# A change to a kernel

A Trainium2 kernel in Tile for eight cores. Each change is traced through the code before it is run; then its result is given, and at the end why.

## The inputs

From the reference program:

~~~python
D_MODEL = 1024
BATCH = 1
SEQ = 2048
DEPTH = 1
CHUNK = 64
CONV_CH = 512
CONV_HEADS = 8
CONV_WIDTH = 31
SSM_CH = 512
SSM_GROUP_CH = 16
SSM_GROUPS = SSM_CH // SSM_GROUP_CH
SSM_STATE = 64
D_MIX = CONV_CH + SSM_CH
D_IN = 2 * CONV_CH + SSM_CH
N_EXPERTS = 64
TOP_K = 8
N_ROUTE_GROUPS = 8
TOPK_ROUTE_GROUPS = 4
D_EXPERT = 256
ROUTED_SCALE = 2.5
MOE_BLOCK = 128
NORM_EPS = 1e-6
kernel_name = 'hymba_conformer_s5_moe_block'
_drawn_inputs = setup_float32
def setup_float32(seed: int = 0) -> dict:
    key = jax.random.key(0)
    ks = iter(jax.random.split(key, 40))
    f32 = jnp.float32
    def nrm(shape, scale):
        return jax.random.normal(next(ks), shape, f32) * scale
    def gain(shape):
        return 1.0 + nrm(shape, 0.05)
    L = DEPTH
    G, P, H = SSM_GROUPS, SSM_STATE, SSM_GROUP_CH
    inp = {}
    inp['x'] = nrm((BATCH, SEQ, D_MODEL), 1.0)
    inp['c'] = nrm((BATCH, D_MODEL), 1.0)
    inp['w_ada'] = nrm((L, D_MODEL, 6 * D_MODEL), D_MODEL ** -0.5)
    inp['b_ada'] = nrm((L, 6 * D_MODEL), 0.02)
    inp['g_pre_mix'] = gain((L, D_MODEL))
    inp['g_post_mix'] = gain((L, D_MODEL))
    inp['w_in'] = nrm((L, D_MODEL, D_IN), D_MODEL ** -0.5)
    inp['conv_w'] = nrm((L, CONV_WIDTH, 1, CONV_CH), CONV_WIDTH ** -0.5)
    inp['conv_b'] = nrm((L, CONV_CH), 0.02)
    inp['conv_ln_g'] = gain((L, CONV_CH))
    inp['conv_ln_b'] = nrm((L, CONV_CH), 0.02)
    inp['ssm_a_re'] = -0.5 + nrm((L, G, P), 0.01)
    inp['ssm_a_im'] = jnp.broadcast_to(jnp.pi * jnp.arange(P, dtype=f32), (L, G, P)) + nrm((L, G, P), 0.01)
    inp['ssm_log_dt'] = jax.random.uniform(next(ks), (L, G), f32, minval=math.log(0.001), maxval=math.log(0.1))
    inp['ssm_b_re'] = nrm((L, G, P, H), (2 * H) ** -0.5)
    inp['ssm_b_im'] = nrm((L, G, P, H), (2 * H) ** -0.5)
    inp['ssm_c_re'] = nrm((L, G, H, P), (2 * P) ** -0.5)
    inp['ssm_c_im'] = nrm((L, G, H, P), (2 * P) ** -0.5)
    inp['ssm_d'] = nrm((L, SSM_CH), 1.0)
    inp['ssm_w_glu'] = nrm((L, SSM_CH, SSM_CH), SSM_CH ** -0.5)
    inp['ssm_b_glu'] = nrm((L, SSM_CH), 0.02)
    inp['g_out_conv'] = gain((L, CONV_CH))
    inp['g_out_ssm'] = gain((L, SSM_CH))
    inp['w_out'] = nrm((L, D_MIX, D_MODEL), D_MIX ** -0.5)
    inp['g_pre_ffn'] = gain((L, D_MODEL))
    inp['g_post_ffn'] = gain((L, D_MODEL))
    inp['w_router'] = nrm((L, D_MODEL, N_EXPERTS), D_MODEL ** -0.5)
    inp['b_router'] = nrm((L, N_EXPERTS), 0.01)
    inp['we_gate'] = nrm((L, N_EXPERTS, D_MODEL, D_EXPERT), D_MODEL ** -0.5)
    inp['we_up'] = nrm((L, N_EXPERTS, D_MODEL, D_EXPERT), D_MODEL ** -0.5)
    inp['we_down'] = nrm((L, N_EXPERTS, D_EXPERT, D_MODEL), D_EXPERT ** -0.5)
    inp['ws_gate'] = nrm((L, D_MODEL, D_EXPERT), D_MODEL ** -0.5)
    inp['ws_up'] = nrm((L, D_MODEL, D_EXPERT), D_MODEL ** -0.5)
    inp['ws_down'] = nrm((L, D_EXPERT, D_MODEL), D_EXPERT ** -0.5)
    return inp
def setup_float32(seed=0):
    import zlib
    import numpy as np
    out = dict(_drawn_inputs(seed))
    spreads = {}
    factors = {'ssm_a_re': 5.791, 'ssm_b_glu': 2.85}
    for name, (base, spread) in spreads.items():
        noise = np.random.default_rng([zlib.crc32(name.encode()), seed]).standard_normal(out[name].shape)
        drawn = base * np.exp(spread * noise) if base else spread * noise
        out[name] = __import__('jax').numpy.asarray(drawn.astype(out[name].dtype))
    for name, factor in factors.items():
        out[name] = (out[name] * factor).astype(out[name].dtype)
    return out
def setup_inputs():
    return {k: jnp.asarray(v).astype(jnp.bfloat16) for k, v in setup_float32(0).items()}
~~~

## The kernel

This version passes the check below. Parts that the changes do not touch are left out, as marked.

~~~python
import math
import numpy as np
from concourse import bass, mybir
from concourse.libnrt import PhysicalAddress, get_dma_mask_from_physical, logical_to_physical_core_id
F32 = mybir.dt.float32
F16 = mybir.dt.float16
BF = mybir.dt.bfloat16
I32 = mybir.dt.int32
ACT = mybir.ActivationFunctionType
ALU = mybir.AluOpType
AX = mybir.AxisListType
ALL8 = [list(range(8))]
# ... lines 13 to 24 left out
        "ssm_c_im": (None, CORES, None, None),
        "ssm_d": (None, CORES),
    }
class Mem:
    def __init__(self, pool, cap):
        self.pool, self.cap, self.used, self.slots, self.ph, self.n = pool, cap, [], {}, (0, 0), 0
        self.top = 0
    def place(self, size, ph):
# ... lines 33 to 40 stand in the diff
        for o, z, p in sorted(u for u in self.used if u[2][0] <= ph[1] and ph[0] <= u[2][1]):
            if o - off >= size:
                break
            off = max(off, o + z)
# ... lines 45 to 51 stand in the diff
        size = int(np.prod(shape[1:])) * (4 if dt in (F32, I32) else 2)
        size = -(-size // 32) * 32
        ph = ph or self.ph
        key = tag or name
        if key not in self.slots:
            self.slots[key] = ([self.place(size, ph) for _ in range(bufs)], size, [0])
        offs, sz, cnt = self.slots[key]
        assert size <= sz, key
        off = offs[cnt[0] % len(offs)]
        cnt[0] += 1
        self.n += 1
        return self.pool.tile(shape, dt, name="%s_%d" % (name, self.n), offset=off)
class View:
    def __init__(self, mem):
        self.mem, self.ph = mem, (0, 2)
    def tile(self, shape, dt, name, ph=None, tag=None, bufs=1):
        return self.mem.tile(shape, dt, name, ph or self.ph, tag, bufs)
def make_consts(nc, pool):
# ... lines 70 to 84 left out
    c["last"] = nc.vector.tensor_copy(sel8[:], ident[0:8, 0:8].unsqueeze(2).to_broadcast([8, 8, 128]))
# ... lines 86 to 90 left out
    c.update(ones=ones, ident=ident, ident16=ident16, identb=identb, ones16=ones16, mean16=mean16)
    return c
def kernel(tc, ins, outs):
    nc = tc.nc
    pid = nc.partition_id()
    V, S, G, T = nc.vector, nc.scalar, nc.gpsimd, nc.tensor
    with tc.sbuf_pool(name="sb", bufs=1) as sb, \
            tc.psum_pool(name="ps", bufs=1) as ps, \
            tc.tile_pool(name="dr", bufs=1, space=bass.MemoryType.DRAM) as dr:
        keep = Mem(sb, 192 * 1024)
        keep.ph = (0, 9)
        keep.reserve("wgu", 65536, 94 * 1024, (2, 4))
        keep.reserve("wdn", 32768, 158 * 1024, (1, 4))
        for name, size, ph, bufs in [("wo", 16384, (0.5, 2), 1), ("oo", 8192, (1, 2), 1), ("x2", 8192, (2, 5), 1), ("h2", 4096, (2, 3.1), 1),
                                     ("wg", 4096, (0.5, 1), 1), ("wgp", 4096, (1, 1), 1), ("mhl", 1536, (1, 2), 1), ("Gf", 2048, (1, 5), 1),
                                     ("Gm", 2048, (1, 2), 1), ("A2", 2048, (1, 2), 1), ("B2", 2048, (1, 2), 1), ("gb", 2048, (0.5, 2), 3),
                                     ("gB", 2048, (1, 2), 1), ("a", 2048, (1, 2), 1), ("x", 4096, (0, 2), 1), ("junk", 2048, (0, 2), 1)]:
            keep.hold(name, size, ph, bufs)
        C = make_consts(nc, keep)
        x2 = keep.tile([128, 2, 1024], F32, name="x2", ph=(2, 5))
        h2 = keep.tile([128, 2, 1024], F16, name="h2", ph=(2, 3.1))
        C["yacc"] = dr.tile([2176, 1024], BF, name="yacc")
        mixer(tc, nc, pid, ins, C, keep, ps, dr, x2, h2)
        moe(tc, nc, pid, ins, outs, C, keep, ps, dr, x2, h2)
def rsq(nc, out, ss, n, tmp, first=None):
    V = nc.vector
    t, u = tmp[:, 0], tmp[:, 1]
    (first or V).tensor_scalar(t, ss, 1.0 / n, EPS, op0=ALU.mult, op1=ALU.add)
    V.tensor_scalar(u.bitcast(I32), t.bitcast(I32), 1, None, op0=ALU.arith_shift_right)
    V.tensor_scalar(t, t, 0.5, None, op0=ALU.mult)
    V.tensor_scalar(out.bitcast(I32), u.bitcast(I32), -1.0, 1597463007.0, op0=ALU.mult, op1=ALU.add)
    for _ in range(2):
        V.tensor_tensor(u, out, out, op=ALU.mult)
        V.tensor_tensor(u, u, t, op=ALU.mult)
        V.scalar_tensor_tensor(out, u, 1.5, out, op0=ALU.subtract, op1=ALU.mult)
class After:
    def __init__(self, tc, eng, first):
        self.tc, self.eng, self.first = tc, eng, first
    def __getattr__(self, name):
        f = getattr(self.eng, name)
        def call(*args, **kw):
            r = f(*args, **kw)
            self.tc.add_manual_dep(r.ins, self.first.ins.name,
                                   mybir.DependencyInfo(mybir.DependencyClass.NoSync, mybir.DependencyReason.DATA), reason="order")
            return r
        return call
def mm(ps, name="mm"):
    return ps.tile([128, 512], F32, name=name, tag="mm", bufs=6)
def mm16(ps):
    return ps.tile([128, 1024], F16, name="mmh", tag="mm", bufs=6)
def load_perm(nc, t, src):
    for r in range(8):
        nc.sync.dma_start(t[16 * r:16 * r + 16, :], src[64 * r:64 * r + 64].rearrange("(g h) -> h g", h=16),
                            allow_slow_non_contiguous=True)
def mixer(tc, nc, pid, ins, C, keep, ps, dr, x2, h2):
    V, S, G, T = nc.vector, nc.scalar, nc.gpsimd, nc.tensor
    P = View(keep)
    P.ph = (0, 2)
    TWO_PI = 6.2831850
    MAGIC = 12582912.0
    id16, idb = C["ident16"], C["identb"]
# ... lines 152 to 189 left out
    for i, nm in enumerate(["conv_b", "conv_ln_g", "conv_ln_b", "g_out_conv"]):
        D(vec[4 * i:4 * i + 4, :], ins[nm][0, :].rearrange("(k p) -> k p", p=128))
    vmask = P.tile([128, 1], F32, name="vmask", ph=(0, 0.8))
    C["rank"] = keep.tile([128, 1], F32, name="rank", ph=(0, 4))
    D(C["rank"][:], C["rank_d"][bass.ds(pid, 1), :, :].rearrange("a p o -> (a p) o"))
    D(vmask[:], C["mask_d"][bass.ds(pid, 1), :, :].rearrange("a p o -> (a p) o"))
    identE = P.tile([128, 128, 32], BF, name="identE", ph=(0, 1))
    ie = G.tensor_copy(identE[:], idb[:].unsqueeze(2).to_broadcast([128, 128, 32]))
    GE = After(tc, G, ie)
    pA = P.tile([8, 128], BF, name="pA", ph=(0, 1))
    for hf in range(2):
# ... lines 201 to 204 left out
    ptb = ps.tile([128, 1024], BF, name="ptb", tag="trb", bufs=2)
    for j in range(4):
        tl_ = T.transpose(ptb[:, 32 + 32 * j:63 + 32 * j], cw[:, 128 * j:128 * j + 128], idb[0:31, 0:31])
# ... lines 208 to 224 left out
    pta, ptc = mm(ps), mm(ps)
# ... lines 226 to 231 left out
    mall = keep.tile([8, 768], F32, name="mall", ph=(0, 1))
# ... lines 233 to 235 left out
    junk = P.tile([128, 1024], F16, name="junk")
    ss = P.tile([128, 4], F32, name="ss", ph=(0, 0.8))
    V.memset(ss[:], 1.0)
    S.activation(junk[:], x[:, 0, :], ACT.Square, accum_out=ss[:, 0:1])
    junk2 = P.tile([128, 1024], F16, name="junk2", ph=(0, 0.3))
    j2 = After(tc, V, C["last"]).scalar_tensor_tensor(junk2[:], x[:, 1, :], 1.0, x[:, 1, :], op0=ALU.mult, op1=ALU.mult, accum_out=ss[:, 1:2])
    S.activation(junk[0:32, :], xh[:], ACT.Square, accum_out=ss[0:32, 2:3])
# ... lines 243 to 245 left out
    xn = P.tile([128, 2, 1024], F16, name="xn", ph=(0, 0.8))
    xhn = P.tile([32, 1024], F16, name="xhn", ph=(0, 0.8))
    V.tensor_scalar(xn[:, 0, :], x[:, 0, :], rs[:, 0:1], None, op0=ALU.mult)
    V.tensor_scalar(xn[:, 1, :], x[:, 1, :], rs[:, 1:2], None, op0=ALU.mult)
    V.tensor_scalar(xhn[:], xh[:], rs[0:32, 2:3], None, op0=ALU.mult)
    px = []
    for k in range(8):
        if k % 3 == 0:
            pq = mm16(ps)
        px.append(pq[:, 288 * (k % 3):288 * (k % 3) + 288])
        for i in range(2):
            T.transpose(px[k][:, 128 * i:128 * i + 128], xn[:, i, 128 * k:128 * k + 128], id16[:])
        xl_ = T.transpose(px[k][:, 256:288], xhn[:, 128 * k:128 * k + 128], id16[0:32, 0:32])
# ... lines 259 to 262 left out
    ptb = ps.tile([128, 1024], BF, name="ptb", tag="trb", bufs=2)
    TD.transpose(ptb[:, 0:8], pA[:], idb[0:8, 0:8])
    TD.transpose(ptb[:, 8:12], ldtw[:], idb[0:4, 0:4])
# ... lines 266 to 273 left out
    for k in range(8):
        dst = wss[:, k, :, :].rearrange("p j (s h) -> p s j h", s=8)
        src = wins[:, k, :].rearrange("p (s j h) -> p s j h", s=8, j=4)
        if k % 2:
            wl = G.tensor_copy(dst, src)
        elif k % 4:
            S.copy(dst, src)
        else:
            VD.tensor_copy(dst, src)
    ptb = ps.tile([128, 1024], BF, name="ptb", tag="trb", bufs=2)
    T.transpose(ptb[:, 0:8], g1[:], idb[0:8, 0:8])
    T.transpose(ptb[:, 8:24], vec[:], idb[0:16, 0:16])
    g1c = P.tile([128, 8], F32, name="g1c", ph=(0, 0.8))
    V.tensor_copy(g1c[:], ptb[:, 0:8])
    vecs = keep.tile([128, 16], F32, name="vecs", ph=(0, 2))
# ... lines 289 to 300 left out
    ph = P.tile([128, 2, 4, 18], F32, name="ph", ph=(0, 0.9))
# ... lines 302 to 306 left out
    S.activation(ph[:], ph[:], ACT.Sin, scale=TWO_PI)
    mcol = keep.tile([128, 48], F32, name="mcol", ph=(0, 1))
# ... lines 309 to 320 left out
    for k in range(8):
        src = px[k][:, 0:256].rearrange("p (i n) -> p i n", i=2)
# ... lines 323 to 394 left out
    wo = P.tile([128, 8, 1024], BF, name="wo", ph=(0.5, 2))
# ... lines 396 to 404 left out
    gains = {}
# ... lines 406 to 409 left out
        gains[gname] = gb
# ... lines 411 to 433 left out
    pidle = mm(ps)
    TI = After(tc, T, C["vin"])
    for _ in range(8):
        TI.matmul(pidle[:], idb[:], wing[:, 0, 0:512], start=True, stop=True)
    ST = After(tc, S, ta)
    ptb = ps.tile([128, 1024], BF, name="ptb", tag="trb", bufs=2)
    T.transpose(ptb[:, 0:64], cin1[:], idb[0:64, 0:64])
    T.transpose(ptb[:, 64:128], cin2[:], idb[0:64, 0:64])
# ... lines 442 to 462 left out
    for nm, off in (("sin", 0.0), ("cos", 0.25)):
        t = P.tile([128, 4, 256], F32, name="tab_" + nm, ph=(0, 1))
        tr = P.tile([128, 4, 256], F32, name="tabr", ph=(0.5, 0.6))
        eng = chain if nm == "cos" else After(tc, G, wl)
        for g in range(4):
            eng.tensor_scalar(t[:, g, :], ic[:], f8[:, g:g + 1], off, op0=ALU.mult, op1=ALU.add)
        eng.tensor_scalar(tr[:], t[:], MAGIC, MAGIC, op0=ALU.add, op1=ALU.subtract)
        tl = eng.tensor_tensor(t[:], t[:], tr[:], op=ALU.subtract)
        sl = ST.activation(t[:], t[:], ACT.Sin, scale=TWO_PI)
        if nm == "cos":
# ... lines 473 to 475 left out
        trig[nm] = t
# ... lines 477 to 479 left out
    V.tensor_copy(Q[:, 112:128], id16[0:16, 0:16])
    Q8 = P.tile([16, 8, 16], BF, name="Q8", ph=(0, 1))
    V.tensor_copy(Q8[:], idb[0:16, 0:16].unsqueeze(1).to_broadcast([16, 8, 16]))
    dgs.append(diag(1, After(tc, G, r2l)))
    zv = zall[:].rearrange("h r g (c t) -> h t g r c", t=8)
    U = P.tile([128, 4, 256], F16, name="U", ph=(0.5, 1))
    for gp in range(2):
        pu = mm(ps)
# ... lines 488 to 490 left out
        ul = ST.copy(U[:, 2 * gp:2 * gp + 2, :].rearrange("p a b -> p (a b)"), pu[:])
    TU = After(tc, T, tu)
    pd = mm(ps)
# ... lines 494 to 498 left out
    pw = ps.tile([128, 1024], F16, name="ptr", tag="trb", bufs=2)
    for g in range(4):
        TU.transpose(pw[:, 128 * g:128 * g + 128], Vp[:, g, 0:8, :].rearrange("p a b -> p (a b)"), id16[:])
        TU.transpose(pw[:, 512 + 128 * g:640 + 128 * g], V2[:, g].rearrange("p a b -> p (a b)"), id16[:])
    S.copy(W1[:].rearrange("p a b -> p (a b)"), pw[:, 0:512])
    V.tensor_copy(W2[:].rearrange("p a b -> p (a b)"), pw[:, 512:1024])
    Tp = P.tile([128, 4, 128], F16, name="Tp", ph=(0.5, 1))
    ptp = mm(ps)
# ... lines 507 to 511 left out
    for g in range(4):
        V.scalar_tensor_tensor(Tp[:, g, :], C["ident"][:], dvec[:, g:g + 1], ptp[:, 128 * g:128 * g + 128], op0=ALU.mult, op1=ALU.add)
# ... lines 514 to 517 left out
    for gp in range(2):
        gs = slice(2 * gp, 2 * gp + 2)
        p1, p2 = mm(ps), mm(ps)
        for g in (2 * gp, 2 * gp + 1):
            o = 256 * (g % 2)
            T.matmul(p1[:, o:o + 256], W1[:, g, :], U[:, g, :], start=True, stop=True)
            pl2 = T.matmul(p2[:, o:o + 256], W2[:, g, :], U[:, g, :], start=True, stop=True)
# ... lines 525 to 536 left out
    C["wdn"] = wdn
# ... lines 538 to 545 left out
    def conv(j, dg, T, units=()):
# ... lines 547 to 555 left out
        pt = mm(ps)
# ... lines 557 to 560 left out
        if VTAPS[j]:
            C["yc"] = V.scalar_tensor_tensor(yc[:, j, :], pt[:, 0:256], vecs[:, j:j + 1], acc[:], op0=ALU.add, op1=ALU.add)
# ... lines 563 to 568 left out
    mhl = P.tile([8, 768], F16, name="mhl", ph=(1, 2))
    SR.copy(mhl[:], mall[:])
    gT = P.tile([64, 8, 256], F16, name="gT", ph=(1, 1))
    for k in range(2):
        py = mm(ps)
        ks = slice(128 * k, 128 * k + 128)
        for g in range(4):
            o = py[:, 128 * g:128 * g + 128]
            T.matmul(o, U[:, g, ks], Tp[:, g, :], start=True, stop=False)
# ... lines 578 to 581 left out
        pg = ps.tile([128, 1024], F16, name="ptr", tag="trb", bufs=2)
        for t in range(8):
            T.transpose(pg[0:64, 128 * t:128 * t + 128], Y[:, t].rearrange("c g h -> c (g h)"), id16[:])
        for hf in range(2):
            (S.copy if hf else V.tensor_copy)(gT[:, 4 * k + 2 * hf:4 * k + 2 * hf + 2, :].rearrange("p s (c t) -> p t s c", t=8),
                                              pg[0:64, :].rearrange("p (t s c) -> p t s c", t=8, s=4)[:, :, 2 * hf:2 * hf + 2, :])
    rows, units = {}, []
    def unit(t, gb, base, add1, hf):
        pt = mm(ps)
        o = base + 512 * hf
        done = 0
        while done < 512:
            r, f = divmod(o + done, 768)
            n = min(512 - done, 768 - f)
            T.matmul(pt[:, done:done + n], C["sel8"][:, r, :], mhl[:, f:f + n], start=True, stop=True)
            done += n
        sl = slice(512 * hf, 512 * hf + 512)
        if gb is not None:
            rt = P.tile([128, 512], F16, name="rt", ph=(1, 1), bufs=4)
            SR.activation(rt[:], pt[:], ACT.Copy, bias=add1)
            (After(tc, G, wl1) if base == 5120 else G).tensor_tensor(t[:, sl], rt[:], gb[:, sl], op=ALU.mult)
        else:
            SR.copy(t[:, sl], pt[:])
    for nm, base, gname, add1 in [("Gm", 2048, "g_post_mix", 0.0), ("A2", 4096, "g_pre_ffn", 1.0), ("B2", 3072, None, 0.0),
                                  ("Gf", 5120, "g_post_ffn", 0.0)]:
        rows[nm] = keep.tile([128, 1024], F16, name=nm, ph=(1, 5 if nm == "Gf" else 2))
        for hf in range(2):
            units.append((rows[nm], gains.get(gname), base, add1, hf))
    C.update(rows)
# ... lines 611 to 620 left out
    for j in (1, 2):
        if j > 1:
            dgs.append(diag(j, VX))
        conv(j, dgs[j][0], After(tc, T, rl2), units)
    dgs.append(diag(3, VX))
    b = P.tile([128, 4, 256], F16, name="b", ph=(1, 2))
    bgh = P.tile([128, 4], F32, name="bgh", ph=(1, 2))
    V.tensor_scalar(bgh[:], bg[:], 0.5, None, op0=ALU.mult)
    gsf = P.tile([128, 4], F32, name="gsf", ph=(1, 2))
    V.tensor_scalar(gsf[:], gs_[:], 0.5, None, op0=ALU.mult)
    bsq = P.tile([128, 4, 256], F16, name="bsq", ph=(1, 1))
    oo = P.tile([128, 2, 1024], F32, name="oo", ph=(2, 2))
    tq = P.tile([128, 2, 4], F32, name="tq", ph=(1, 2))
    rab = P.tile([128, 4], F32, name="rab", ph=(1, 2))
    for j in range(4):
        pt = mm(ps)
        for g in range(4):
            T.matmul(pt[:, 0:256], wgp[:, g, j, :], gB[:, g, :], start=g == 0, stop=g == 3)
        sg = P.tile([128, 256], F32, name="sg", ph=(1, 1), tag="sg", bufs=4)
        th = S.activation(sg[:], pt[:, 0:256], ACT.Tanh, scale=0.5, bias=bgh[:, j:j + 1])
        V.scalar_tensor_tensor(b[:, j, :], sg[:], 1.0, gB[:, j, :], op0=ALU.add, op1=ALU.mult)
    epsc = P.tile([128, 1], F32, name="epsc2", ph=(1, 2))
    V.memset(epsc[:], EPS)
    warm = P.tile([128, 1], F32, name="warm0", ph=(1, 1))
    S1 = After(tc, S, th)
    S1.activation(warm[:], epsc[:], ACT.Sqrt)
    conv(3, dgs[3][0], After(tc, T, rl2), units)
    bs = P.tile([128, 4, 256], F16, name="bs", ph=(1, 2))
    VD = After(tc, V, C["yc"])
# ... lines 650 to 653 left out
    def sums(t):
        pss = ps.tile([128, 8], F32, name="pss", tag="mm", bufs=6)
        for i in range(2):
            for j in range(4):
                T.matmul(pss[:, i:i + 1], split(t, j, i), C["ones16"][:, 0:1], start=j == 0, stop=j == 3)
        return pss
    def part(t, i, hf, w0, TT):
        po = mm(ps)
        for j in range(4):
            TT.matmul(po[:], split(t, j, i), wo[:, w0 + j, 512 * hf:512 * hf + 512], start=j == 0, stop=j == 3)
        return po
    pm = mm(ps)
    for j in range(4):
        T.matmul(pm[:, 0:256], C["mean16"][:], yc[:, j, :], start=j == 0, stop=j == 3)
# ... lines 668 to 670 left out
    sq = P.tile([128, 4, 256], F16, name="sq", ph=(1, 1))
    for j in range(4):
        S.activation(sq[:, j, :], dd[:, j, :], ACT.Square)
    pss = sums(bsq)
    S1.activation(tq[:, 0, 2:4], pss[:, 0:2], ACT.Sqrt, scale=1.0 / 2048, bias=epsc[:])
    V.reciprocal(rab[:, 2:4], tq[:, 0, 2:4])
    def side(i, hf):
        po = part(bs, i, hf, 4, T)
# ... lines 679 to 684 stand in the diff
    sd = P.tile([128, 256], F32, name="sd", ph=(1, 1))
    rt_ = S1.activation(sd[:], pvv[:, 0:256], ACT.Sqrt, bias=epsc[:])
    S2 = After(tc, S, rt_)
    warm = P.tile([128, 1], F32, name="warm3", ph=(1, 1))
    S2.activation(warm[:], epsc[:], ACT.Silu)
    V.reciprocal(sd[:], sd[:])
    a = P.tile([128, 4, 256], F16, name="a", ph=(1, 2))
    asq = P.tile([128, 4, 256], F16, name="asq", ph=(1, 1))
    for j in range(4):
        dm = V.tensor_tensor(dd[:, j, :], dd[:, j, :], sd[:], op=ALU.mult)
        sl_ = S2.activation(a[:, j, :], dd[:, j, :], ACT.Silu, bias=vecs[:, 8 + j:9 + j], scale=vecs[:, 4 + j:5 + j])
    warm = P.tile([128, 1], F32, name="warm1", ph=(2, 2))
    SQ = After(tc, S, sl_)
    SQ.activation(warm[:], epsc[:], ACT.Sqrt)
# ... lines 699 to 706 left out
    SQ.activation(tq[:, 0, 0:2], pss[:, 0:2], ACT.Sqrt, scale=1.0 / 512, bias=epsc[:])
    V.reciprocal(rab[:, 0:2], tq[:, 0, 0:2])
    def fetch_gate_up(js, mark):
        G.tensor_copy(wgu[0:1, js[0]:js[-1] + 1, 0, 0:1], mark)
        G.tensor_copy(wgu[0:1, js[0]:js[-1] + 1, 0, 256:257], mark)
        for j in js:
            for q, nm in enumerate(("we_gate", "we_up")):
                nc.sync.dma_start(wgu[:, j, :, 256 * q:256 * q + 256], ins[nm][0, bass.ds(pid + 8 * j, 1), :, :].rearrange("a (k p) n -> p (a k) n", p=128))
    C["fetch"] = fetch_gate_up
    wgu = P.tile([128, 8, 8, 512], BF, name="wgu", ph=(2, 4))
    C["wgu"] = wgu
    mark = gB[0:1, 3, 254:255]
    wsg = P.tile([128, 8, 512], BF, name="wsg", ph=(2, 3.1))
    wr = P.tile([128, 8, 64], BF, name="wr", ph=(2, 3.1))
    br = P.tile([128, 64], BF, name="br", ph=(2, 3.1))
    for t in (wr, wsg):
        G.tensor_copy(t[0:1, 0, 0:1], mark)
    G.tensor_copy(br[0:1, 0:1], mark)
    G.tensor_copy(wsg[0:1, 0, 256:257], mark)
    nc.sync.dma_start(wr[:], ins["w_router"][0].rearrange("(k p) n -> p k n", p=128))
    nc.sync.dma_start(br[:], ins["b_router"][0, :].partition_broadcast(128))
    nc.sync.dma_start(wsg[:, :, 0:256], ins["ws_gate"][0].rearrange("(k p) n -> p k n", p=128))
    nc.sync.dma_start(wsg[:, :, 256:512], ins["ws_up"][0].rearrange("(k p) n -> p k n", p=128))
# ... lines 730 to 765 stand in the diff
SPILL = 5
EARLY = 4
PIECES = {4: (0, 1), **{b: (b - 3,) for b in range(5, 19)}}
def moe_consts(nc, C, P, G):
    V = nc.vector
    iv = P.tile([128, 16], I32, name="iv", ph=(3, 3.9))
    tokT = P.tile([128, 16], F16, name="tokT", ph=(3, 3.9))
    G.iota(iv[:].rearrange("p (r i) -> p r i", i=2), pattern=[[256, 8], [1, 2]], base=1, channel_multiplier=2)
    G.tensor_copy(tokT[:], iv[:])
    io128 = P.tile([128, 128], F16, name="io128", ph=(3, 3.9))
    G.iota(io128[:], pattern=[[1, 128]], base=0, channel_multiplier=0, allow_small_or_imprecise_dtypes=True)
    ltab = P.tile([128, 128, 2], F16, name="ltab", ph=(3, 3.9))
    G.tensor_scalar(ltab[:], io128[:].unsqueeze(2).to_broadcast([128, 128, 2]), 1.0, None, op0=ALU.add)
    btab = P.tile([128, 16, 128], F16, name="btab", ph=(3, 3.9))
    G.tensor_copy(btab[:], io128[:, 0:16].unsqueeze(2).to_broadcast([128, 16, 128]))
    tri = P.tile([128, 128], F16, name="tri", ph=(3, 3.9))
    G.affine_select(out=tri[:], in_=C["ones16"][:], pattern=[[1, 128]], compare_op=ALU.is_gt, fill=0.0, base=0, channel_multiplier=-1)
    G.tensor_scalar(tri[:], tri[:], 1.0, None, op0=ALU.subtract)
    d0 = P.tile([128, 8, 16], F32, name="d0", ph=(3, 3.9))
    V.memset(d0[:], 1.0)
    V.memset(d0[:, :, 0:1], 0.0)
    one8 = P.tile([128, 8], F32, name="one8", ph=(3, 4))
    V.memset(one8[:], 1.0)
    jm = P.tile([128, 8], F32, name="jm", ph=(3, 3.9))
    G.memset(jm[:], 1.0)
    G.affine_select(out=jm[:], in_=jm[:], pattern=[[-16, 8]], compare_op=ALU.is_ge, fill=0.0, base=0, channel_multiplier=1)
    G.affine_select(out=jm[:], in_=jm[:], pattern=[[16, 8]], compare_op=ALU.is_ge, fill=0.0, base=15, channel_multiplier=-1)
    pidx = P.tile([128, 1], I32, name="pidx", ph=(3, 3.9))
    G.iota(pidx[:], pattern=[[0, 1]], base=0, channel_multiplier=1)
    io72 = P.tile([128, NB], F32, name="io72", ph=(3, 3.9))
    G.iota(io72[:], pattern=[[1, NB]], base=0, channel_multiplier=0, allow_small_or_imprecise_dtypes=True)
    lidx = P.tile([128, 1], F32, name="lidx", ph=(3, 4))
    G.iota(lidx[:], pattern=[[0, 1]], base=2048, channel_multiplier=1, allow_small_or_imprecise_dtypes=True)
    lane0 = P.tile([128, 1], F32, name="lane0", ph=(3, 4))
    G.iota(lane0[:], pattern=[[0, 1]], base=0, channel_multiplier=1, allow_small_or_imprecise_dtypes=True)
    return tokT, io128, ltab, btab, tri, d0, one8, jm, pidx, io72, lidx, lane0
def moe(tc, nc, pid, ins, outs, C, keep, ps, dr, x2, h2):
    V, S, G, T = nc.vector, nc.scalar, nc.gpsimd, nc.tensor
    P = View(keep)
    P.ph = (3, 4)
    id16, idf, idb = C["ident16"], C["ident"], C["identb"]
    yacc, wgu, wdn = C["yacc"], C["wgu"], C["wdn"]
    wsg, wr, br = C["wsg"], C["wr"], C["br"]
    hall = dr.tile([2048, 1024], F16, name="hall")
# ... lines 810 to 832 stand in the diff
    for f in range(2):
        pgs, pus = mm(ps), mm(ps)
        for k in range(8):
            T.matmul(pgs[:, 0:256], wsg[:, k, 128 * f:128 * f + 128], h2T[:, k, :], start=k == 0, stop=k == 7)
        for k in range(8):
            T.matmul(pus[:, 0:256], wsg[:, k, 256 + 128 * f:384 + 128 * f], h2T[:, k, :], start=k == 0, stop=k == 7)
        sils = P.tile([128, 256], F32, name="sils%d" % f, ph=(3, 3.2))
        SK.activation(sils[:], pgs[:, 0:256], ACT.Silu)
        shared.append((sils, pus))
    bia = P.tile([128, 2, 64], F32, name="bia", ph=(3, 3.1))
    V.tensor_tensor(bia[:], score[:], br[:].unsqueeze(1).to_broadcast([128, 2, 64]), op=ALU.add)
# ... lines 844 to 863 left out
    for i in range(2):
        V.scalar_tensor_tensor(rep[:, i, :], score[:, i, :], 1.0, rep[:, i, :], op0=ALU.mult, op1=ALU.mult, accum_out=ssum[:, i:i + 1])
    V.tensor_scalar(ssum[:, 0:2], ssum[:, 0:2], 1e-20, None, op0=ALU.add)
    V.reciprocal(ssum[:, 2:4], ssum[:, 0:2])
    gate = P.tile([128, 2, 8, 8], F16, name="gate", ph=(3, 3.1))
    gT64 = P.tile([64, 2, 128], F16, name="gT64", ph=(3, 3.1))
    pg = ps.tile([128, 1024], F16, name="ptr", tag="trb", bufs=2)
    for i in range(2):
        gl_ = V.tensor_scalar(gate[:, i].rearrange("p q j -> p j q"), rep[:, i, :].rearrange("p (j q) -> p j q", j=8), ssum[:, 2 + i:3 + i], 2.5,
                        op0=ALU.mult, op1=ALU.mult)
# ... lines 874 to 879 stand in the diff
    hcol.__exit__(None, None, None)
    for f, (sils, pus) in enumerate(shared):
        After(tc, V, gl_).tensor_tensor(mTs[:, f, :], sils[:], pus[:, 0:256], op=ALU.mult)
    C["fetch"](range(4, 8), gall[0:1, 0, 0, 0:4].unsqueeze(2))
    VG = After(tc, V, gl_)
    VG.tensor_scalar(pidx[:], pidx[:], 15, None, op0=ALU.bitwise_and)
    bidx = P.tile([128, 1], F32, name="bidx", ph=(3, 3.9))
    VG.tensor_copy(bidx[:], pidx[:])
    pt = ps.tile([128, 1024], F16, name="ptr", tag="trb", bufs=2)
    for t in range(16):
        T.transpose(pt[:, 8 * t:8 * t + 8], gall[:, t // 2, t % 2, :], id16[0:8, 0:8])
# ... lines 891 to 894 left out
    pp = mm(ps)
    Mf = M[:].rearrange("p j t -> p (j t)")
    T.matmul(pp[:, 128:256], C["ones16"][:], Mf, start=True, stop=True)
    T.matmul(pp[:, 0:128], tri[:], Mf, start=True, stop=True)
    fj = lambda t: t[:].rearrange("p j t -> p (j t)")
    inc = P.tile([128, 8, 16], F32, name="inc", ph=(3, 3.9))
    V.tensor_tensor_scan(fj(inc), fj(d0), pp[:, 128:256], 0.0, op0=ALU.mult, op1=ALU.add)
# ... lines 902 to 915 left out
    G.tensor_copy(tokB[:], tokT[:].unsqueeze(1).to_broadcast([128, 8, 16]))
    b2 = V.tensor_tensor(B[:, 2], fj(bfl).unsqueeze(1).to_broadcast(sh), btab[:], op=ALU.is_equal)
# ... lines 918 to 920 left out
    ptab = mm(ps)
    sh4 = [128, 8, 128, 2]
    lane = lambda j: lf[:, j, :].rearrange("p (a c) -> p a c", c=2).unsqueeze(2).to_broadcast(sh4)
    lanes = ltab[:].unsqueeze(1).to_broadcast(sh4)
    As = {j: P.tile(sh4, F16, name="Ag%d" % j, ph=(3.2, 3.9)) for j in (6, 7)}
    G.tensor_tensor(As[7][:], lane(7), lanes, op=ALU.subtract)
    for t in range(16):
        S.activation(As[6][:, t // 2, :, t % 2], io128[:], ACT.Square, bias=nlf[:, t:t + 1])
    rl_ = S.activation(As[6][:], As[6][:], ACT.Relu, scale=-1.0, bias=1.0)
    After(tc, S, rl_).activation(As[7][:], As[7][:], ACT.Square)
    S.activation(As[7][:], As[7][:], ACT.Relu, scale=-1.0, bias=1.0)
# ... lines 932 to 948 left out
    V.tensor_tensor_scan(binc[:], one8[:], nb[:], 0.0, op0=ALU.mult, op1=ALU.add)
    bq = P.tile([128, 4], F32, name="bq", ph=(3, 3.9))
    jt = P.tile([128, 8], F32, name="jt", ph=(3, 3.9))
    V.scalar_tensor_tensor(jt[:], jm[:], 1.0, nb[:], op0=ALU.mult, op1=ALU.mult, accum_out=bq[:, 1:2])
    V.scalar_tensor_tensor(jt[:], jm[:], 1.0, binc[:], op0=ALU.mult, op1=ALU.mult, accum_out=bq[:, 2:3])
# ... lines 954 to 959 left out
    V.tensor_scalar(Sel[:], io72[:], bq[:, 2:3], None, op0=ALU.is_equal)
    tT = P.tile([128, 2, 128], F16, name="tT", ph=(3.2, 4))
    pt3 = ps.tile([128, 1024], F16, name="ptr", tag="trb", bufs=2)
    for v in range(2):
        T.transpose(pt3[:, 128 * v:128 * v + 128], tab[:, v].rearrange("p j b -> p (j b)"), id16[:])
    V.tensor_copy(tT[:].rearrange("p a b -> p (a b)"), pt3[:, 0:256])
    pf = mm(ps)
    for v in range(2):
        T.matmul(pf[:, OWN * v:OWN * v + OWN], tT[:, v, :], Sel[:, 0:OWN], start=True, stop=True)
    def slots(tok, gate, n, nm):
        ig = P.tile([128, n], I32, name="idg" + nm)
        V.tensor_scalar(ig[:], tok, 1.0, 0.0, op0=ALU.subtract, op1=ALU.max)
        gf = P.tile([128, n], F32, name="fl" + nm)
        S.copy(gf[:], gate)
        sf = P.tile([128, 2, n], F32, name="sf" + nm)
        si = P.tile([128, 2, n], I32, name="si" + nm)
        V.tensor_scalar(sf[:, 0, :], tok, 0.5, lidx[:, 0:1], op0=ALU.is_lt, op1=ALU.mult)
# ... lines 977 to 979 left out
        isc = P.tile([128, n], I32, name="ids" + nm)
        V.tensor_tensor(isc[:], sf[:, 0, :], sf[:, 1, :], op=ALU.add)
        return ig, gf, isc
    idg, fl, ids = slots(pf[:, 0:OWN], pf[:, OWN:2 * OWN], OWN, "_own")
    je = P.tile([1, OWN], F32, name="je", ph=(3.2, 3.9))
    V.memset(je[:], 0.0)
    for j in range(7):
        V.scalar_tensor_tensor(je[:], io72[0:1, 0:OWN], binc[0:1, j:j + 1], je[:], op0=ALU.is_ge, op1=ALU.add)
# ... lines 988 to 993 left out
    V.scalar_tensor_tensor(jt7[:, 0:7], binc[:, 0:7], lane0[:, 0:1], one8[:, 0:7], op0=ALU.is_le, op1=ALU.mult, accum_out=jr[:])
    V.scalar_tensor_tensor(brow[:, 256:257], jr[0:NB], 8.0, C["rank"][0:NB], op0=ALU.mult, op1=ALU.add)
# ... lines 996 to 999 left out
    P.ph = (4, 4.6)
# ... lines 1001 to 1004 left out
    def flip(xg):
        pq = ps.tile([128, 1024], F16, name="ptr", tag="trb", bufs=2)
        for k in range(8):
            T.transpose(pq[:, 128 * k:128 * k + 128], xg[:, 128 * k:128 * k + 128], id16[:])
        xT = P.tile([128, 1024], F16, name="xT", bufs=3)
        S.copy(xT[:, 0:512], pq[:, 0:512])
        V.tensor_copy(xT[:, 512:1024], pq[:, 512:1024])
# ... lines 1012 to 1015 left out
    def gate_up(xT, w, gate_ap):
        pgu = mm(ps)
# ... lines 1018 to 1024 left out
    def turn(m):
        pm = ps.tile([128, 1024], F16, name="ptr", tag="trb", bufs=2)
        for f in range(2):
            T.transpose(pm[:, 128 * f:128 * f + 128], m[:, 128 * f:128 * f + 128], id16[:])
# ... lines 1029 to 1032 left out
    def down(mT, w, ids_ap):
        ye = P.tile([128, 1024], BF, name="ye", bufs=3)
        for hf in range(2):
            po = mm(ps)
            for f in range(2):
                T.matmul(po[:], mT[:, 128 * f:128 * f + 128], w[1](f, hf), start=f == 0, stop=f == 1)
            ev = (S.copy, V.tensor_copy)[hf](ye[:, 512 * hf:512 * hf + 512], po[:])
            lastS.append(ev)
# ... lines 1041 to 1043 left out
    def share():
        pr = mm(ps)
        T.matmul(pr[0:NB, 0:256], Sel[:], tT[:].rearrange("p a b -> p (a b)"), start=True, stop=True)
        S.copy(brow[:, 0:256], pr[0:NB, 0:256])
# ... lines 1048 to 1052 left out
    def pick():
# ... lines 1054 to 1056 left out
        V.tensor_tensor_scan(cum[:], one8[0:32], sur[:], 0.0, op0=ALU.mult, op1=ALU.add)
# ... lines 1058 to 1060 left out
        V.scalar_tensor_tensor(g, lane0[0:32], 8.0, C["rank"][0:32], op0=ALU.mult, op1=ALU.add)
        V.scalar_tensor_tensor(t8[:], cum[:], g, one8[0:32], op0=ALU.is_le, op1=ALU.mult, accum_out=r)
        V.scalar_tensor_tensor(t8[:], cum[:], g, sur[:], op0=ALU.is_le, op1=ALU.mult, accum_out=lo)
        V.tensor_tensor(ok, g, cum[:, 7:8], op=ALU.is_lt)
        V.scalar_tensor_tensor(row, r, float(NB), g, op0=ALU.mult, op1=ALU.add)
        V.scalar_tensor_tensor(row, row, float(OWN - (NB - 1)), lo, op0=ALU.add, op1=ALU.subtract)
        V.tensor_tensor(row, row, ok, op=ALU.mult)
# ... lines 1068 to 1075 left out
    def spread(xr):
        pq = ps.tile([128, 1024], F16, name="ptr", tag="trb", bufs=2)
        T.transpose(pq[:, 0:32], xr[:, 0:128], id16[0:32, 0:32])
        T.transpose(pq[:, 32:64], xr[:, 128:256], id16[0:32, 0:32])
        T.transpose(pq[0:1, 64:96], xr[:, 256:257], id16[0:32, 0:32])
        eF = P.tile([1, 32], I32, name="eF")
        V.tensor_copy(eF[:], pq[0:1, 64:96])
        return slots(pq[:, 0:32], pq[:, 32:64], 32, "_all") + (eF,)
    def borrow(e, late=False, n=None):
        ph, nm = ((4.5, 4.6), "_late") if late else ((4, 4.6), "")
        wgs = P.tile([128, 8, 512], BF, name="wgs" + nm, ph=ph, bufs=SPILL - EARLY if late else EARLY)
        wds = [P.tile([128, 1, 1024], BF, name="wds" + nm, ph=ph, bufs=2 * (SPILL - EARLY if late else EARLY)) for _ in range(2)]
        src = lambda nm: ins[nm][0, bass.ds(e, 1), :, :].rearrange("a (k p) n -> p (a k) n", p=128)
        pieces = [[(wgs[:, :, 0:256], src("we_gate"))], [(wgs[:, :, 256:512], src("we_up"))], [(wds[f][:], src("we_down")[:, f:f + 1]) for f in range(2)]]
# ... lines 1090 to 1101 left out
    pidle = mm(ps)
    for _ in range(8):
        T.matmul(pidle[:], idb[:], wdn[:, 0, 0, 0:512], start=True, stop=True)
# ... lines 1105 to 1107 left out
    for b in range(BLOCKS):
        if b + 4 < BLOCKS:
            xg.append(gather(cols(b + 4)[0]))
# ... lines 1111 to 1114 left out
        if b + 2 < BLOCKS:
            xT.append(flip(xg[b + 2]))
        mT = turn(ml[b])
        if b + 1 < BLOCKS:
            ml.append(gate_up(xT[b + 1], weights(b + 1), cols(b + 1)[1]))
# ... lines 1120 to 1123 left out
        for n in PIECES.get(b, ()):
# ... lines 1125 to 1133 left out
            for dst, src in piece:
                GP.tensor_copy(dst[0:1, 0, 0:1], ml[b][0:1, 0:1])
                nc.sync.dma_start(dst, src)
    pidle = mm(ps)
    for _ in range(18):
        T.matmul(pidle[:], idb[:], wsd[:, 0, 0:512], start=True, stop=True)
    idF, flF, isF, eF = tabs["all"]
    (_, (kmax,)) = nc.values_load_multi_w_load_instructions(kmi[0:1, 0:1], min_val=0, max_val=32)
    with tc.For_i(SPILL, kmax) as b:
# ... lines 1143 to 1149 left out
        for dst, src in sum(todo, []):
            nc.sync.dma_start(dst, src)
        down(turn(gate_up(flip(gather(cidg[:])), w, cg[:, 0:1])), w, cids[:])
    P.ph = (5, 5)
# ... lines 1154 to 1156 left out
    st = P.tile([128, 4], F32, name="st5")
    rr = P.tile([128, 4], F32, name="rr5")
    epsc = P.tile([128, 1], F32, name="epsc")
    V.memset(epsc[:], EPS)
    warm = P.tile([128, 1], F32, name="warm5")
    After(tc, S, lastS[-2]).activation(warm[:], epsc[:], ACT.Sqrt)
    ov = outs[0][0].rearrange("(r p i) (h d) -> p i h r d", p=128, i=2, h=2)
    pys = [mm(ps) for _ in range(4)]
    for i in range(2):
        for hf in range(2):
            for f in range(2):
                T.matmul(pys[2 * i + hf][:], mTs[:, f, 128 * i:128 * i + 128], wsd[:, f, 512 * hf:512 * hf + 512], start=f == 0, stop=False)
    with tc.collective(replica_groups=ALL8, shared_outs=[ys[:], fin[:]], sems=8) as col:
# ... lines 1170 to 1174 left out
        for i in range(2):
# ... lines 1176 to 1178 left out
            for hf in range(2):
                col.wait_inc(col.sems[2 * i + hf], 16, acquire=[ys[:, i, hf]])
                for r in range(8):
                    T.matmul(py[hf][:], idb[:], ys[:, i, hf, r, :], start=False, stop=r == 7)
                S5.activation(jk[:], py[hf][:], ACT.Square, accum_out=st[:, 2 * i + hf:2 * i + hf + 1])
            for hf in range(2):
                if hf:
                    sm = V.tensor_tensor(rr[:, i:i + 1], st[:, 2 * i:2 * i + 1], st[:, 2 * i + 1:2 * i + 2], op=ALU.add)
                sl = slice(512 * hf, 512 * hf + 512)
                (After(tc, V, sm) if hf else V5).tensor_tensor(yt[:, sl], py[hf][:], C["Gf"][:, sl], op=ALU.mult)
            root = S.activation(rr[:, i:i + 1], rr[:, i:i + 1], ACT.Sqrt, scale=1.0 / 1024, bias=epsc[:])
            V.reciprocal(rr[:, 2 + i:3 + i], rr[:, i:i + 1])
            for hf in range(2):
                sl = slice(512 * hf, 512 * hf + 512)
                last = V.scalar_tensor_tensor(xo[:, i, sl], yt[:, sl], rr[:, 2 + i:3 + i], x2[:, i, sl], op0=ALU.mult, op1=ALU.add)
            V5, S5 = After(tc, V, last), After(tc, S, root)
            for arm in tc.SwitchCoreId([mybir.EngineType.Pool], n=128):
                me = arm.logical % 8
                phys = [logical_to_physical_core_id(arm.logical - me + r, arm.node_id_4) for r in range(8)]
                dst = PhysicalAddress.from_phys(phys[0])
                for hf in range(2):
                    col.remote_dma(fin[:, i, hf, me, :], xo[:, i, 512 * hf:512 * hf + 512], remote_sem=col.sems[4 + 2 * i + hf], pid=dst.pnc,
                                   routing_id=dst.rid, dma_engine_mask=get_dma_mask_from_physical(arm.pa.phys, dst.phys))
                if me == 0:
                    for q in (2 * i, 2 * i + 1):
# ... lines 1204 to 1206 stand in the diff
~~~

## The check

Each version is built for the chip and then run in the instruction-level simulator with its race detector on. The run must end, and the outputs must be finite and agree with the reference within bounds. A version can fail by a data race, a semaphore race, a deadlock, NaN or inf, wrong values, a read of memory that it has not written, or a refusal by the build. The simulator fills memory that was never written with NaN and refuses most reads of bytes that still belong to an earlier tile. Tile gives a tile its slot at its first write; tiles of one tag take their slots in the order in which the code first writes them, while other ready work may be reordered; a deadlock over slots is found when the kernel is built.

## Change 1, to the kernel above

~~~diff
--- before.py
+++ after.py
@@ -33,8 +33,10 @@
         late = 94 * 1024
         lows = (0, late, 158 * 1024) if ph[1] < 0.5 else (158 * 1024, 142 * 1024, 126 * 1024, late, 0) if ph[1] < 1 else (late, 0) if ph[1] < 2 or ph[0] > 4 else (0,)
         off = next((s for s in (self.fit(size, ph, low) for low in lows) if s + size <= self.cap), None)
+        if off is None:
+            for o,z,p in sorted(u for u in self.used if u[2][0] <= ph[1] and ph[0] <= u[2][1]): print("U",o,z,p,[k for k,v in self.slots.items() if o in v[0] and v[1]==z])
         assert off is not None, ("sbuf full", size, ph)
-        self.used.append((off, size, ph))
+        self.used.append((off, size, ph)); self.__dict__.setdefault("nm",{}).__setitem__(off, ph)
         self.top = max(self.top, off + size)
         return off
     def fit(self, size, ph, off):
@@ -45,7 +47,7 @@
         return off
     def reserve(self, name, size, off, ph):
         self.slots[name] = ([off], size, [0])
-        self.used.append((off, size, ph))
+        self.used.append((off, size, ph)); self.__dict__.setdefault("nm",{}).__setitem__(off, ph)
     def hold(self, name, size, ph, bufs=1):
         self.slots[name] = ([self.place(size, ph) for _ in range(bufs)], size, [0])
     def tile(self, shape, dt, name, ph=None, tag=None, bufs=1):
@@ -679,6 +681,18 @@
         sl = slice(512 * hf, 512 * hf + 512)
         S1.activation(oo[:, i, sl], po[:], ACT.Copy, scale=rab[:, 2 + i:3 + i])
     side(0, 0)
+    pmd = ps.tile([128, 24], F32, name="pmd", tag="mm", bufs=6)
+    for q, m0 in ((0, 32), (1, 24)):
+        for k in range(8):
+            r, f = divmod(m0 + k, 6)
+            T.matmul(pmd[:, 8 * q + k:8 * q + k + 1], mhl[:, 128 * f:128 * f + 128], id16[0:8, r:r + 1], start=True, stop=True)
+    for k in range(8):
+        T.matmul(pmd[:, 16 + k:17 + k], gains["g_pre_ffn"][0:1, 128 * k:128 * k + 128], idb[0:1, 0:1], start=True, stop=True)
+    modT = keep.tile([128, 2, 8], F32, name="modT", ph=(1, 3.1))
+    gpT = P.tile([128, 8], F32, name="gpT", ph=(1, 2))
+    S1.copy(gpT[:], pmd[:, 16:24])
+    S1.copy(modT[:, 1, :], pmd[:, 8:16])
+    V.scalar_tensor_tensor(modT[:, 0, :], pmd[:, 0:8], 1.0, gpT[:], op0=ALU.add, op1=ALU.mult)
     pvv = mm(ps)
     for j in range(4):
         T.matmul(pvv[:, 0:256], C["mean16"][:], sq[:, j, :], start=j == 0, stop=j == 3)
@@ -730,36 +744,46 @@
     C.update(wsg=wsg, wr=wr, br=br)
     fetch_gate_up(range(4), gB[0:1, 3, 252:256].unsqueeze(2))
     st = P.tile([128, 8], F32, name="st", ph=(2, 2))
-    ro = P.tile([128, 8], F32, name="ro", ph=(2, 2))
-    def norm(c):
-        V.tensor_tensor(st[:, c:c + 1], st[:, c:c + 1], st[:, c + 1:c + 2], op=ALU.add)
-        r = SQ.activation(st[:, c + 1:c + 2], st[:, c:c + 1], ACT.Sqrt, scale=1.0 / 1024, bias=epsc[:])
-        V.reciprocal(ro[:, c:c + 1], st[:, c + 1:c + 2])
-        return ro[:, c:c + 1], r
+    ro = P.tile([128, 4], F32, name="ro", ph=(2, 2))
+    ogm = P.tile([128, 2, 1024], F32, name="ogm", ph=(2, 2))
+    xn = keep.tile([128, 2, 1024], F16, name="xn", ph=(2, 3.1))
     halves = [(hf, slice(512 * hf, 512 * hf + 512)) for hf in range(2)]
-    rn = []
+    seq = [None]
+    def VS(name, *args, **kw):
+        r = getattr(After(tc, V, seq[0]) if seq[0] is not None else V, name)(*args, **kw)
+        seq[0] = r
+        return r
+    def ssq(t, c):
+        SQ.activation(junk[:], t, ACT.Square, accum_out=st[:, c:c + 1])
+        return SQ.activation(st[:, 4 + c:5 + c], st[:, c:c + 1], ACT.Sqrt, scale=1.0 / 1024, bias=epsc[:])
     for i in range(2):
         pas = [part(a, i, hf, 0, T) for hf in range(2)]
         for hf, sl in halves:
-            V.scalar_tensor_tensor(oo[:, i, sl], pas[hf][:], rab[:, i:i + 1], oo[:, i, sl], op0=ALU.mult, op1=ALU.add)
-            SQ.activation(junk[:, sl], oo[:, i, sl], ACT.Square, accum_out=st[:, 4 * i + hf:4 * i + hf + 1])
-            (V if i and hf else G).tensor_tensor(oo[:, i, sl], oo[:, i, sl], rows["Gm"][:, sl], op=ALU.mult)
-        rn.append(norm(4 * i)[0])
-    rn2 = []
+            VS("scalar_tensor_tensor", oo[:, i, sl], pas[hf][:], rab[:, i:i + 1], oo[:, i, sl], op0=ALU.mult, op1=ALU.add)
+        ssq(oo[:, i, :], i)
+        for hf, sl in halves:
+            og = ogm[:, i, sl]
+            if hf and not i:
+                VS("tensor_tensor", og, oo[:, i, sl], rows["Gm"][:, sl], op=ALU.mult)
+            else:
+                C["pool"] = G.tensor_tensor(og, oo[:, i, sl], rows["Gm"][:, sl], op=ALU.mult)
     for i in range(2):
+        VS("reciprocal", ro[:, i:i + 1], st[:, 4 + i:5 + i])
         for hf, sl in halves:
-            V.scalar_tensor_tensor(x2[:, i, sl], oo[:, i, sl], rn[i], x[:, i, sl], op0=ALU.mult, op1=ALU.add)
-            SQ.activation(junk[:, sl], x2[:, i, sl], ACT.Square, accum_out=st[:, 4 * i + 2 + hf:4 * i + 3 + hf])
-            r = (V if hf else G).tensor_tensor(oo[:, i, sl], x2[:, i, sl], rows["A2"][:, sl], op=ALU.mult)
-            if not hf:
-                C["pool"] = r
-        r, last = norm(4 * i + 2)
-        rn2.append(r)
+            VS("scalar_tensor_tensor", x2[:, i, sl], ogm[:, i, sl], ro[:, i:i + 1], x[:, i, sl], op0=ALU.mult, op1=ALU.add)
+        last = ssq(x2[:, i, :], 2 + i)
     for i in range(2):
+        VS("reciprocal", ro[:, 2 + i:3 + i], st[:, 6 + i:7 + i])
         for hf, sl in halves:
-            V.scalar_tensor_tensor(h2[:, i, sl], oo[:, i, sl], rn2[i], rows["B2"][:, sl], op0=ALU.mult, op1=ALU.add)
+            VS("tensor_scalar", xn[:, i, sl], x2[:, i, sl], ro[:, 2 + i:3 + i], None, op0=ALU.mult)
+        if i == 0:
+            for fn, t in (("mult", "A2"), ("add", "B2")):
+                src = xn if t == "A2" else h2
+                G.tensor_tensor(h2[:, 0, 0:512], src[:, 0, 0:512], rows[t][:, 0:512], op=getattr(ALU, fn))
+                VS("tensor_tensor", h2[:, 0, 512:1024], src[:, 0, 512:1024], rows[t][:, 512:1024], op=getattr(ALU, fn))
     warm = P.tile([128, 1], F32, name="warm2", ph=(2, 2))
     After(tc, S, last).activation(warm[:], epsc[:], ACT.Sigmoid)
+    C.update(xn=xn, modT=modT)
 VTAPS = (0, 0, 6, 14)
 NB = 80
 OWN = 16
@@ -810,23 +834,38 @@
     gall = P.tile([8, 8, 2, 128], F16, name="gall", ph=(2, 3.9))
     hcol = tc.collective(replica_groups=ALL8, shared_outs=[hall[:], gall[:]], sems=3)
     col = hcol.__enter__()
-    for i in range(2):
+    def send(i):
         col.remote_dma_broadcast_einops(hall[:].rearrange("(r i) d -> r i d", i=2)[:, i, :], h2[:, i, :],
                                          remote_sem=col.sems[i], repeat="R p f -> S (R p) f")
-    tokT, io128, ltab, btab, tri, d0, one8, jm, pidx, io72, lidx, lane0 = moe_consts(nc, C, P, After(tc, G, C["pool"]))
+    send(0)
+    xn, modT = C["xn"], C["modT"]
     h2T = P.tile([128, 8, 256], F16, name="h2T", ph=(3, 3.1))
-    for k in range(8):
-        pq = ps.tile([128, 1024], F16, name="ptr", tag="trb", bufs=2)
-        for i in range(2):
-            T.transpose(pq[:, 128 * i:128 * i + 128], h2[:, i, 128 * k:128 * k + 128], id16[:])
-        (S.copy if k % 2 else V.tensor_copy)(h2T[:, k, :], pq[:, 0:256])
-    pl = mm(ps)
+    pqs = [ps.tile([128, 1024], F16, name="ptr", tag="trb", bufs=2) for _ in range(2)]
     for i in range(2):
         for k in range(8):
-            T.matmul(pl[:, 64 * i:64 * i + 64], h2T[:, k, 128 * i:128 * i + 128], wr[:, k, :], start=k == 0, stop=k == 7)
+            o = 256 * (k % 4) + 128 * i
+            T.transpose(pqs[k // 4][:, o:o + 128], xn[:, i, 128 * k:128 * k + 128], id16[:])
+    for k in range(8):
+        o = 256 * (k % 4)
+        if k % 2:
+            S.activation(h2T[:, k, :], pqs[k // 4][:, o:o + 256], ACT.Identity, scale=modT[:, 0, k:k + 1], bias=modT[:, 1, k:k + 1])
+        else:
+            ev = V.tensor_scalar(h2T[:, k, :], pqs[k // 4][:, o:o + 256], modT[:, 0, k:k + 1], modT[:, 1, k:k + 1], op0=ALU.mult, op1=ALU.add)
+    VE = After(tc, V, ev)
+    for fn, t in (("mult", "A2"), ("add", "B2")):
+        src = xn if t == "A2" else h2
+        tk = G.tensor_tensor(h2[:, 1, 0:512], src[:, 1, 0:512], C[t][:, 0:512], op=getattr(ALU, fn))
+        VE.tensor_tensor(h2[:, 1, 512:1024], src[:, 1, 512:1024], C[t][:, 512:1024], op=getattr(ALU, fn))
+    C["pool"] = tk
+    tokT, io128, ltab, btab, tri, d0, one8, jm, pidx, io72, lidx, lane0 = moe_consts(nc, C, P, After(tc, G, tk))
+    pls = [ps.tile([128, 64], F32, name="pl", tag="mm", bufs=6) for _ in range(2)]
+    for k in range(8):
+        for i in range(2):
+            T.matmul(pls[i][:], h2T[:, k, 128 * i:128 * i + 128], wr[:, k, :], start=k == 0, stop=k == 7)
     R3 = lambda t: t[:].rearrange("p i (g e) -> p (i g) e", g=8)
     score = P.tile([128, 2, 64], F32, name="score", ph=(3, 3.1))
-    sg = S.activation(score[:].rearrange("p i e -> p (i e)"), pl[:, 0:128], ACT.Sigmoid)
+    for i in range(2):
+        sg = S.activation(score[:, i, :], pls[i][:], ACT.Sigmoid)
     SK = After(tc, S, sg)
     mTs = P.tile([128, 2, 256], F16, name="mTs", ph=(3, 5))
     shared = []
@@ -874,6 +913,7 @@
         T.transpose(pg[0:64, 128 * i:128 * i + 128], gate[:, i].rearrange("p q j -> p (q j)"), id16[:])
     S.copy(gT64[:].rearrange("p i t -> p (i t)"), pg[0:64, 0:256])
     col.remote_dma_broadcast_einops(gall[:], gT64[:], remote_sem=col.sems[2], rearrange="R (S j) i t -> S j R i t")
+    send(1)
     col.wait_inc(col.sems[2], 16, acquire=[gall[:]])
     for i in range(2):
         col.wait_inc(col.sems[i], 16, acquire=[hall[:].rearrange("(r i) d -> r i d", i=2)[:, i, :]])
@@ -1204,3 +1244,10 @@
                         col.wait_inc(col.sems[4 + q], sum(bin(get_dma_mask_from_physical(c, dst.phys)).count("1") for c in phys),
                                      acquire=[fin[:, q // 2, q % 2]])
                         G.dma_start(ov[:, q // 2, q % 2], fin[:, q // 2, q % 2])
+_of = Mem.tile
+def _t(self, shape, dt, name, ph=None, tag=None, bufs=1):
+    r = _of(self, shape, dt, name, ph, tag, bufs)
+    if name == "xn":
+        for o,z,p in sorted(u for u in self.used if u[2][0] <= 3.1 and 2 <= u[2][1]): print("U",o,z,p,[k for k,v in self.slots.items() if o in v[0] and v[1]==z])
+    return r
+Mem.tile = _t
~~~

### Trace

1. The diff in order.
- `place`/`reserve`: a print on failure and an extra dict `nm`.
- After `side(0, 0)`: `pmd` [128,24] F32 (tag "mm"), 24 one-column matmuls, and new tiles `modT` (1,3.1) and `gpT` (1,2).
- Mixer tail: `ro` shrinks. `ogm` (8192 B, (2,2)) and `xn` (name "xn", (2,3.1)) are new, and the norms are reordered through `VS` and `ssq`. The rows of h2 for i=0 are made here.
- moe: `send(0)`, router transposes from `xn` into two "trb" banks, `h2T` from `modT`, h2 i=1 made here from `C["A2"]`/`C["B2"]`, and two `pl` banks.
- `send(1)` moves behind the gate broadcast.
- End of file: `Mem.tile` is wrapped with a print.

2. Debug code. `nm` is created with `setdefault` in the instance dict, so `__init__` need not define it. `_t` passes all six arguments on and returns the tile. `View.tile` calls `self.mem.tile`, which reaches `_t` with the same arguments. Allocation does not change.

3. `pmd` matmuls. Do the columns name the right modulation rows? For q=0, k=0, m0=32: divmod(32,6) gives r=5, f=2, and flat element 5·768+256 = 4096, the base of A2. The middle trip k=4 gives (6,0), flat 4608 = 4096+512. The last, k=7, gives (6,3), flat 4992. For q=1, m0=24 gives (4,0), flat 3072, the base of B2; the last, 31, gives (5,1), flat 3968. The operands are lhsT [8,128] F16 and rhs `id16[0:8, r:r+1]`, K=8, output [128,1]. Each has start=True and is never added to, so clearing the bits of the bank leaves earlier data intact; the Trainium skill's PSUM page says `first_mm` clears bits, not data. The 24 columns are 96 B, inside one bank.

4. `modT`. `gains["g_pre_ffn"][0:1, ...]` with `idb[0:1, 0:1]` turns the gain onto partitions. Then (scale + 1)·gain goes to `modT[:,0]` and the B2 shift to `modT[:,1]`, each written before h2T reads it. The VectorE op has one PSUM input, `pmd[:, 0:8]`, which is legal.

5. PSUM tags. "mm" has six slots. At the router two `pls` are taken, then four `pgs`/`pus`: six in all. `pls` are read by the Sigmoids and freed, and `pus` are freed by the mTs products before the count tables need more. The two `pqs` use both "trb" slots, and each evacuation depends on transposes and on `modT`, which is written earlier. The accumulations interleaved over i sit in two different banks, so no `first_mm` clears the other's bits. No cycle here.

6. Collective. `send(1)` reads `h2[:, 1, :]`, whose writers are `tk` and the `VE` op, both earlier in code. `col.sems[1]` is still waited for 16 after it, and `hcol.__exit__` still follows. `send(0)` has both halves of `h2[:, 0]` written in the mixer. The increments per semaphore are unchanged.

7. `A2` and `B2` have phase (1,2) but are now read in moe. Could a phase-3 tile own their bytes before the last read? `h2T` has phase (3,3.1) and searches from 0. `wo`, 16384 B and held first of the ordinary holds, ends at phase 2 and offers space low down. Whether a later placement fills that gap is in left-out lines. This stays a lesser risk: `VE` comes after `ev`, which writes h2T, so an overlap would be circular.

8. New name `xn`. Who owns the bytes? The mixer already has `xn = P.tile([128, 2, 1024], F16, name="xn", ph=(0, 0.8))`, and `P = View(keep)` forwards to the same `Mem`. The new line is `keep.tile([128, 2, 1024], F16, name="xn", ph=(2, 3.1))`. In `Mem.tile`, `key = tag or name` is "xn", and `if key not in self.slots` is false. `place` is therefore not called, and phase (2,3.1) is never entered in `used`. The size assertion holds, 4096 ≤ 4096, so nothing refuses it there. The tile returns at the offset chosen for phase (0,0.8).

9. Where is that offset? For ph[1]=0.8 `lows` is (158K, 142K, 126K, 94K, 0). `fit` from 158K must end by 192K, so a 4096 B tile starts between 158K and 188K. If that is full, the next three lows start it at 94K or above. `keep.reserve("wgu", 65536, 94 * 1024, (2, 4))` covers 94K–158K and `keep.reserve("wdn", 32768, 158 * 1024, (1, 4))` covers 158K–190K. Every start from 94K to 188K meets one of them. Only the last low, 0, escapes, and only if everything above 94K is full in phases 0–0.8. Some phase-0 placements are left out, but that low is a last resort.

10. What does the overlap do? Take wdn. Its tile is made before `C["wdn"] = wdn`, ahead of `conv`, and it is read in moe by `T.matmul(pidle[:], idb[:], wdn[:, 0, 0, 0:512], ...)` and as a down weight. The new `xn` gets its bytes at its first write, the VS `tensor_scalar`, and has to await wdn's release, which follows wdn's last reader. The down matmuls need `mT`, from gathered `hall` rows and the index tables; those need the gate, which needs `score`, then `h2T`, then the transposes of `xn`. So xn's first write waits for readers that wait for xn. With wgu the circle is the same: `fetch_gate_up(range(4), ...)` writes wgu before xn, and wgu is read only in the expert blocks. This cycle does not depend on timing.

11. Space. `ogm` adds 8192 B in phase 2 below 94K, in place of in-place products. The holds printed for phase 2 come to about 61.5K, with wsg 8K, wr 1K, ogm 8K and gall 4K to add, plus b, bs and constants. That is near 94K, but the left-out tiles prevent a total. A "sbuf full" assertion is possible, not shown.

12. Weighing. The arithmetic of modT, the PSUM use and the semaphores hold up. The name collision puts the long-lived new `xn` on bytes of wdn or wgu while those still have readers downstream of xn. The forecast is a slot deadlock found when the kernel is built; a refusal for lack of space is the next most likely, then a read of bytes owned by another tile.

Verdict before the run: it deadlocks (chance of passing: 5 in 100).

### Result

The version deadlocked.

~~~text
concourse.bass_interp.DeadlockException: Deadlock detected!
Tile xn_175_1309 (needed by I-1353, InstTensorScalarPtr from kernel.py::134) is waiting for a slot of tag 'offset=190944 bytes=4096 bufs=1 align_bytes=32' of pool 'sb' (bufs=1); live tiles on the bytes of that tag's free slots: wdn_122_849.
If tiles on the same bytes must be live at the same time, give one of them other bytes, for example with offset= or a larger ring window.
Core 0, ins I-1354, InstTensorScalarPtr from kernel.py::134 deadlocked waiting for instruction I-1353, InstTensorScalarPtr from kernel.py::134 to start in instruction I-1354
Core 0, ins I-1355, InstTensorTensor from kernel.py::782 deadlocked waiting for instruction I-1353, InstTensorScalarPtr from kernel.py::134 to complete in instruction I-1355
Core 0, ins I-1356, InstTensorTensor from kernel.py::134 deadlocked waiting for instruction I-1354, InstTensorScalarPtr from kernel.py::134 to complete in instruction I-1356
Core 0, ins I-1357, InstTensorTensor from kernel.py::782 deadlocked waiting for instruction I-1355, InstTensorTensor from kernel.py::782 to complete in instruction I-1357
Core 0, ins I-1368, InstRemoteDMABroadcastHostgenTri
~~~

## Trying a fix

Steps 8 to 10: `xn_175_1309` got the old slot at 190944, whose 4096 bytes meet `wdn_122_849`, reserved up to 194560. The tile needs bytes nobody downstream holds. The `x` slot costs phase 2 no space, unlike a new name; its hold must last to 3.1.

~~~diff
--- before.py
+++ after.py
@@ -107,5 +107,5 @@
                                      ("wg", 4096, (0.5, 1), 1), ("wgp", 4096, (1, 1), 1), ("mhl", 1536, (1, 2), 1), ("Gf", 2048, (1, 5), 1),
                                      ("Gm", 2048, (1, 2), 1), ("A2", 2048, (1, 2), 1), ("B2", 2048, (1, 2), 1), ("gb", 2048, (0.5, 2), 3),
-                                     ("gB", 2048, (1, 2), 1), ("a", 2048, (1, 2), 1), ("x", 4096, (0, 2), 1), ("junk", 2048, (0, 2), 1)]:
+                                     ("gB", 2048, (1, 2), 1), ("a", 2048, (1, 2), 1), ("x", 4096, (0, 3.1), 1), ("junk", 2048, (0, 2), 1)]:
             keep.hold(name, size, ph, bufs)
         C = make_consts(nc, keep)
@@ -747,5 +747,5 @@
     ro = P.tile([128, 4], F32, name="ro", ph=(2, 2))
     ogm = P.tile([128, 2, 1024], F32, name="ogm", ph=(2, 2))
-    xn = keep.tile([128, 2, 1024], F16, name="xn", ph=(2, 3.1))
+    xn = keep.tile([128, 2, 1024], F16, name="xn", ph=(2, 3.1), tag="x")
     halves = [(hf, slice(512 * hf, 512 * hf + 512)) for hf in range(2)]
     seq = [None]
~~~

The new tile starts at 56832, clear of both weight reservations. Its first write waits for the printed `x2` products, the last visible readers of `x`, and all four precede it in code. The longer hold keeps phase 3 tiles off these 4096 bytes; it may push some of them upward, so a full SBUF or another overlap remains possible. The late reads of `A2` and `B2` and the moved send are first exercised now. Passing is more likely than not. Chance of passing: 66 in 100.

The patched version passed the check.

The run confirms the diagnosis and the new place for the tile; nothing ran on a chip. The patch cures the fault and keeps every part of the change. It gives up 4096 bytes during phases 3 to 3.1. The wait for `x` adds no queue order among the printed lines, since the `VS` chain already puts all four `x2` products before the write to `xn`; left-out readers of `x` are not shown. The two edits were tested together.

## Why change 1 failed

The deciding rule is in the kernel's own `Mem.tile`: `place` weighs phases only for a key not yet in `slots`, so a reused key keeps its first offset whatever `ph` says. Tile then makes a later tile on overlapping bytes wait for the earlier one's last use. Before the change "xn" named only the early tile, whose phases end at 0.8, before wdn's begin at 1.

On a chip. The build stops while the instructions are being ordered, so no program exists and nothing reaches a chip.

The trace in hindsight. Steps 8 to 10 decided it, and they hold: the reused key, the offset above 94K, and the circle through wdn. Step 9 left open which weight tile would block, because the early placements are not printed; the message settles it.

Step 11's doubt about space closes for the failing version, since its build got as far as ordering instructions. The patched version also fits with `ogm` kept.

Step 7's doubt about `A2` and `B2` rested on left-out placements. The patched version keeps their holds at phases (1, 2) and passed, so it has no such fault. Its longer hold for `x` can move phase 3 placements, so the run does not settle the point for the failing version.

To carry over. When a change adds a tile through an allocator that keys its slots by name, search the whole kernel for that name: a reused key silently inherits the old offset, and the new phase range is never checked against tiles that are live later.
